# A change to a kernel

A Trainium2 kernel in raw Bass. Each change is traced through the code before it is run; then its result is given, and at the end why.

## The inputs

From the reference program:

~~~python
D_MODEL = 1024
BATCH = 1
SEQ = 1024
DEPTH = 2
GRID_W = 64
CTX_LEN = 256
D_MIX = 1024
HEAD_DIM = 64
EPS = 1e-6
A_GROUPS = 4
A_WIDTH = A_GROUPS * HEAD_DIM
CHUNK = 128
B_HEADS = 8
B_KV_HEADS = 2
B_GROUP = B_HEADS // B_KV_HEADS
B_WIDTH = B_HEADS * HEAD_DIM
B_KV_WIDTH = B_KV_HEADS * HEAD_DIM
Q_BLOCK = 128
ATTN_SCALE = HEAD_DIM ** -0.5
ROPE_THETA = 10000.0
HALF_ROT = HEAD_DIM // 2
ROPE_FREQS = HALF_ROT // 2
C_HEADS = 4
C_WIDTH = C_HEADS * HEAD_DIM
M_CHUNK = 128
F_BIAS_LO = 3.0
F_BIAS_HI = 6.0
SPLIT_SIZES = (A_WIDTH, A_WIDTH, A_WIDTH,
               B_WIDTH, B_KV_WIDTH, B_KV_WIDTH, B_WIDTH,
               C_WIDTH, C_WIDTH, C_WIDTH, C_WIDTH, C_WIDTH, 4 * C_HEADS)
D_IN = 3 * A_WIDTH + 2 * B_WIDTH + 2 * B_KV_WIDTH + 5 * C_WIDTH + 4 * C_HEADS
DEPTH_2 = 1
GLA_HEADS = 4
GLA_DK = 128
GLA_DV = 256
GLA_RANK = 16
GLA_TAU = 16.0
GLA_CHUNK = 64
GLA_QK = GLA_HEADS * GLA_DK
GLA_V = GLA_HEADS * GLA_DV
RET_HEADS = 4
RET_DK = 128
RET_DV = 256
def setup_inputs(seed=0):
    out = dict(first_inputs(seed))
    for name, value in second_inputs(seed + 1).items():
        if name != "x":
            out[name + "_2"] = value
    return out
def setup_inputs(seed=0):
    import zlib
    import numpy as np
    out = dict(_drawn_inputs(seed))
    spreads = {}
    factors = {'b_s': 8.0,
     'g_q': 8.0,
     'g_k': 8.0,
     'g_head': 5.52,
     'b_router_group_2': 3.547,
     'b_router_expert_2': 3.763}
    for name, (base, spread) in spreads.items():
        noise = np.random.default_rng([zlib.crc32(name.encode()), seed]).standard_normal(out[name].shape)
        drawn = base * np.exp(spread * noise) if base else spread * noise
        out[name] = __import__('jax').numpy.asarray(drawn.astype(out[name].dtype))
    for name, factor in factors.items():
        out[name] = (out[name] * factor).astype(out[name].dtype)
    return out
~~~

## The kernel

This version passes the check below. Parts that the changes do not touch are left out, as marked.

~~~python
from contextlib import ExitStack
import numpy as np
import concourse.bass as bass
from concourse import mybir
F32 = mybir.dt.float32
I32 = mybir.dt.int32
U32 = mybir.dt.uint32
ALU = mybir.AluOpType
ACT = mybir.ActivationFunctionType
AX = mybir.AxisListType.X
NC_T = 2
NL_T = 8
NT = NC_T + NL_T
T = NT * 128
# ... lines 15 to 24 left out
        self.sem, self.step, self.n, self.at, self.counted = sem, step, 0, {}, False
    def by(self, *key):
        self.n += self.step
        assert self.at.setdefault(key, self.n) == self.n, key
        return self.sem, self.step
    def of(self, *key):
        return self.sem, (self.at[key] if self.counted else self.at.get(key, 1))
# ... lines 32 to 38 left out
    def seq(self, e, ins):
        self.n += 1
        ins.then_inc(self.sem, 1)
        e.wait_ge(self.sem, self.n)
# ... lines 43 to 59 left out
        ins = e.matmul(out, l, r, start=(i == 0), stop=(i == n - 1))
    return ins
def turn(e, pairs, idn):
    for o, i in pairs:
        ins = e.transpose(o, i, idn)
    return ins
def tile(t):
    return slice(t * 128, (t + 1) * 128)
# ... lines 68 to 71 left out
        self.arena, self.at = arena, 0
# ... lines 73 to 84 left out
def lockstep(units):
    units = list(units)
    while units:
        units = [u for u in units if next(u, units) is not units]
def rounds(units):
    units = list(units)
    while units:
        units = [u for u in units if next(u, units) is not units]
# ... lines 93 to 102 left out
class Blocks:
# ... lines 104 to 106 left out
    def order(self):
# ... lines 108 to 115 left out
    before = None
# ... lines 117 to 120 left out
        before = u
    next(before, None)
    next(before, None)
def program(nc, I, out):
    with ExitStack() as ctx:
        arena = ctx.enter_context(nc.sbuf_tensor("arena", [128, ARENA], F32))
        psum = ctx.enter_context(nc.psum_tensor("psum", [128, 8, 512], F32))
# ... lines 128 to 144 left out
        P = [psum[:, i, :] for i in range(8)]
# ... lines 146 to 151 left out
        vo, ao, go = own("vector_step"), own("scalar_step"), own("gpsimd_step")
# ... lines 153 to 161 left out
        al = Arena(arena)
        ident, ones, sel4, bsel, small = al(128), al(128), al(4, 128), al(128), al(64)
# ... lines 164 to 190 left out
        def weight(name, cols):
            return wslot[wat[name]][:, 0:8 * cols].rearrange("p (k n) -> p k n", k=8)
        def load_w(e, name, src, cols, freed=None):
            if freed is not None:
                e.wait_ge(*freed)
            e.dma_start(weight(name, cols), src).then_inc(*w_in_[wat[name]].by(name))
        def w_ready(name):
            return w_in_[wat[name]].of(name)
        proj, turned, prod = signal("pe_projected"), signal("pe_turned"), signal("pe_multiplied")
        acop, aexp, arst = signal("a_copied"), signal("a_exponentials"), signal("a_rstd")
        vsta, vcop, vmul = signal("v_statistics"), signal("v_copied"), signal("v_products")
# ... lines 202 to 226 left out
        def pe_block(e, f, n, i):
            pair, wk, w, T = f.sets[n]
# ... lines 229 to 304 left out
        def v_weight_sums(e, wk, w, T, plain, freed=None):
# ... lines 306 to 310 left out
            e.tensor_tensor(T[0], w[:, lo, R], w[:, lo, L], ALU.subtract).then_inc(*wsum.by(wk, 1))
# ... lines 312 to 315 left out
            e.tensor_tensor(T[1], w[:, hi, R], T[0], ALU.subtract).then_inc(*wsum.by(wk, 2))
# ... lines 317 to 320 left out
            e.tensor_tensor(T[2], w[:, hi, L], T[1], ALU.subtract).then_inc(*wsum.by(wk, 4))
# ... lines 322 to 370 left out
        def a_setup(e):
            e.wait_ge(*cv_in.of(1))
            e.wait_ge(*vmul.of("eps"))
            for i in range(2):
                if i:
                    e.wait_ge(*vmul.of("silu", 0))
                e.activation(ctmp, cvec[:, i], ACT.Exp, scale=-1.0).then_inc(*aexp.by("silu", i))
# ... lines 378 to 412 left out
        def pe_ada_turn(e, n, g, mrow, bank, copied):
            e.wait_ge(*copied.of("ada", n, g))
            turn(e, [(bank[:, tile(j)], mrow[:, j, :]) for j in range(4)], ident).then_inc(*turned.by("ada", n, g))
# ... lines 416 to 421 left out
        al.at = top
# ... lines 423 to 427 left out
        al.at = keep + 18212
        n_ss = al(NT)
        bc1, bu2, bu3 = al(256), al(256), al(256)
        al.at = keep + 9252
# ... lines 432 to 490 left out
        def a_norm_stats(e, t):
            e.wait_ge(*rows_in[t].of("in", 0))
            ao.seq(e, e.activation(xnT[:, :, tile(t)], Y[:, t, :].rearrange("p (k x) -> p k x", k=8), ACT.Square,
                                   accum_out=n_ss[:, t:t + 1]))
# ... lines 495 to 514 left out
        al.at = keep
# ... lines 516 to 529 left out
        def pe_gm_tile(e, l, t):
            w0, w1 = weight(("in", l, 0), 512), weight(("in", l, 1), 512)
            full = t in tiles_of(l)
            c0 = 0 if full else 256
# ... lines 534 to 697 left out
        def v_gm_tile(e, l, t):
            x_ = vu[:, t % 4, :]
            v4 = x_[:, 0:256].rearrange("p (g d) -> p g d", g=4)
            t1, t2, t3, t4, st = t1a[:, t % 2, :], t2a[:, t % 2, :], t3a[:, t % 2, :], t4a[:, t % 2, :], sta[:, t % 2, :]
# ... lines 702 to 742 left out
            e.tensor_reduce(st[:, 4:8], q4, AX, ALU.add).then_inc(*vsta.by("gm", l, t))
            yield
            e.wait_ge(*arst.of("gm", l, t))
            e.tensor_tensor(v4, v4, bc(st[:, 4:8], 64), ALU.mult).then_inc(*vmul.by("gmn", l, t))
# ... lines 747 to 764 left out
        def v_gm(e, l):
# ... lines 766 to 772 left out
            gates, units = [v_weight_sums(e, ("in", l, g), weight(("in", l, g), 512), parts(bT[g]),
# ... lines 774 to 821 left out
        al.at = keep
        KV, kT, qT = al(NT, 256), al(2, T), al(4, T)
# ... lines 824 to 848 left out
        def k_before(l, t, step):
            order = [u for p in k_order(l) for u in (2 * p, 2 * p + 1)]
# ... lines 851 to 854 left out
        def z_before(l, t):
            order = [qk_pair(l, n) for n, k in enumerate(qk_sets(l)) if k[0] == "z"]
# ... lines 857 to 948 left out
        def pe_qk_turns(e, l, n):
            for p in turns_in(l, n)[0]:
                for t in (2 * p, 2 * p + 1):
# ... lines 952 to 954 left out
                    turn(e, [(P[2 + t % 2][:, tile(g)], kds[:, k_slot(l, t), g, :]) for g in range(2)], ident
                         ).then_inc(*turned.by("k", l, t))
            for p in turns_in(l, n)[1]:
                for t in (2 * p, 2 * p + 1):
                    e.wait_ge(*vmul.of("qk", l, t, "q"))
                    if t - 2 in tiles_of(l):
                        e.wait_ge(*acop.of("qT", l, t - 2))
                    turn(e, [(P[4 + t % 2][:, tile(j)], qs[:, t % 4, tile(j)]) for j in range(4)], ident
                         ).then_inc(*turned.by("q", l, t))
        def a_qk_turns(e, l, n):
# ... lines 965 to 967 left out
                    e.activation(kT[:, :, tile(t)], P[2 + t % 2][:, 0:256].rearrange("p (g t) -> p g t", g=2),
                                 ACT.Copy).then_inc(*acop.by("kT", l, t))
# ... lines 970 to 976 stand in the diff
        def gate_of(l, kind, t):
            if kind == "s" and t in late_gates(l):
# ... lines 979 to 987 left out
        def a_gate(e, l, kind, t):
            x, y = gate_of(l, kind, t)
            gate_whole(e, l, kind, t)
            order = [(k, u) for k, j, gen in qk_sets(l) if k != "q" for u in (2 * qk_pairs(l)[j], 2 * qk_pairs(l)[j] + 1)]
            older = [g for g in order[:order.index((kind, t))] if g[1] % 2 == t % 2]
# ... lines 993 to 999 left out
        def a_qk(e, l):
            f = qk_blocks(l)
            N = len(f.sets)
            def norm(t, kind):
                st = qk_parts(l, t, kind)[4]
                e.wait_ge(*vsta.of("qk", l, t, kind))
                a_inv_root(e, st, 64).then_inc(*arst.by("qk", l, t, kind))
# ... lines 1007 to 1027 left out
        def g_qk(e, l, first):
# ... lines 1029 to 1046 left out
            def rotate(t, kind):
                n, x_, y_, z_, st = qk_parts(l, t, kind)
# ... lines 1049 to 1104 left out
        def v_qk(e, l, sums):
# ... lines 1106 to 1108 left out
            def xyz(t, kind):
                n, x_, y_, z_, st = qk_parts(l, t, kind)
# ... lines 1111 to 1117 left out
            def scaled(ts, kind):
                for t in ts:
                    x3, y3, st, n = xyz(t, kind)
                    e.wait_ge(*arst.of("qk", l, t, kind))
                    e.tensor_tensor(x3, x3, bc(st, 64), ALU.mult).then_inc(*vsta.by("qks", l, t, kind))
            def gained(ts, kind):
                for t in ts:
                    x3, y3, st, n = xyz(t, kind)
# ... lines 1126 to 1128 left out
            def turned_in(ts, kind):
                for t in ts:
                    if t >= NC_T:
                        x3, y3, st, n = xyz(t, kind)
                        e.wait_ge(*vsta.of("qkn", l, t, kind))
                        e.tensor_tensor(y3, x3, mid(rope[:, t - NC_T, 0:64], n), ALU.mult).then_inc(*vsta.by("qky", l, t, kind))
            def added(ts, kind):
                for t in ts:
                    if t >= NC_T:
                        n, x_, y_, z_, st = qk_parts(l, t, kind)
# ... lines 1139 to 1200 left out
                    pass
        al.at = mark
        Pm, PT, sts = al(2, 2 * T), al(7, 512), al(6, 8)
# ... lines 1204 to 1210 stand in the diff
            return NC_T if att_units(l)[u][0] < NC_T else NT
        def ada_step(l, u):
            ng, step, at = (8, 4, 2) if l == 0 else (12, 2, 4)
            return (u - at) // step if u >= at and (u - at) % step == 0 and (u - at) // step < ng else None
# ... lines 1215 to 1224 left out
        def copied_P(l, u, g):
            return (vcop if g in P_ON_V else acop).of("PT", l, u, g)
        def PT_of(l, u, g):
            return PT[:, (sum(att_tiles(l, i) // 2 for i in range(u)) + g) % 7, :]
        def att_scores(l, u, r):
            if att_tiles(l, u) == NT:
                return S5[:, r * T:(r + 1) * T]
            return P[3 * r + u % 2][:, 0:NC_T * 128]
        def score_parts(l, u):
            if att_tiles(l, u) < NT:
                return [(0, 0, 256), (1, 0, 256)]
            return [(0, 1024, 1280), (1, 256, 768), (0, 0, 512), (1, 768, 1280), (0, 512, 1024), (1, 0, 256)]
        def att_ring(l):
            units, order = att_units(l), []
# ... lines 1239 to 1250 stand in the diff
                    order.append(("mod", mul))
            return order
        def att_bank(l, *user):
            return P[5 + att_ring(l).index(user) % 3]
        def ring_read(l, user):
            kind = user[0]
            if kind == "values":
                return acop.of("values", l, user[1])
# ... lines 1259 to 1262 left out
            if kind == "out":
                return vmul.of("att", l, user[1])
            return vmul.of("ada", *ada_later(l)[user[1]])
        def pe_att(e, l):
            units, ring = att_units(l), att_ring(l)
            def take(*user):
                i = ring.index(user)
# ... lines 1270 to 1272 left out
            def scores(u):
                t, h = units[u]
                n = att_tiles(l, u) * 128
                if u == 0:
# ... lines 1277 to 1279 left out
                    e.wait_ge(*acop.of("qT", l, NT - 1))
                    e.wait_ge(*acop.of("kT", l, 2 * k_order(l)[-1] + 1))
                elif n == T:
                    e.wait_ge(*aexp.of("att", l, u - 1, 0))
                elif u >= 2:
                    e.wait_ge(*aexp.of("att", l, u - 2, 0))
                for r, a_, b_ in score_parts(l, u):
                    if (r, a_, n) == (1, 0, T):
# ... lines 1288 to 1294 stand in the diff
                b, ng = take("values", w), att_tiles(l, w) // 2
                for g in range(ng):
                    e.wait_ge(*copied_P(l, w, g))
                    for j in range(2):
                        ins = e.matmul(b[64 * j:64 * j + 64, 0:256],
                                       KV[:, 2 * g + j, 128 + 64 * (h // 4):192 + 64 * (h // 4)],
                                       PT_of(l, w, g)[:, 256 * j:256 * j + 256], start=(g == 0), stop=(g == ng - 1))
                ins.then_inc(*prod.by("values", l, w))
            def turn_P(v, g):
                b, n = take("P", v, g), att_tiles(l, v) * 128
                turn(e, [(b[:, tile(2 * j + r)], Pm[:, v % 2, r * n + (2 * g + j) * 128:r * n + (2 * g + j + 1) * 128])
                         for j in range(2) for r in range(2)], ident).then_inc(*turned.by("P", l, v, g))
            def turn_values(w):
                b = take("out", w)
                e.wait_ge(*acop.of("values", l, w))
                turn(e, [(b[:, tile(r)], Of[:, 2 * (w % 2) + r, :]) for r in range(2)], ident).then_inc(*turned.by("values", l, w))
            for u in range(len(units) + 2):
                v, w, mul = u - 1, u - 2, ada_step(l, u)
                if u < len(units):
                    scores(u)
# ... lines 1315 to 1328 stand in the diff
                    pe_ada_turn(e, *ada_later(l)[mul], mrow1, take("mod", mul), acop)
        def v_att(e, l):
            units, last = att_units(l), None
            for u in range(len(units) + 2):
# ... lines 1333 to 1355 stand in the diff
                        if g < att_tiles(l, v) // 2:
                            e.wait_ge(*turned.of("P", l, v, g))
                            e.tensor_copy(PT_of(l, v, g), att_bank(l, "P", v, g)).then_inc(*vcop.by("PT", l, v, g))
                if w >= 0:
                    t, h = units[w]
                    st = sts[:, w % 6, :]
                    e.wait_ge(*aexp.of("att", l, w, 0))
                    vo.seq(e, e.reciprocal(st[:, 6:8], st[:, 4:6]))
                    e.wait_ge(*turned.of("values", l, w))
                    if last:
                        e.wait_ge(*last)
                    y4 = att_bank(l, "out", w)[:, 0:256].rearrange("p (r k d) -> p r k d", r=2, k=2)
                    e.tensor_reduce(att2, y4.rearrange("p r k d -> p r d k"), AX, ALU.add).then_inc(*vmul.by("att", l, w))
                    e.wait_ge(*vmul.of("att", l, w))
                    for r in range(2):
                        yv = Y[:, t, 256 + 64 * (h + r):320 + 64 * (h + r)]
                        ins = e.scalar_tensor_tensor(yv, att2[:, r, :], st[:, 6 + r:7 + r], yv, ALU.mult, ALU.mult)
# ... lines 1373 to 1378 left out
                if mul is not None:
                    v_ada_mod(e, *ada_later(l)[mul], att_bank(l, "mod", mul))
        def a_att(e, l):
# ... lines 1382 to 1387 stand in the diff
                        if u > 1 and r:
# ... lines 1389 to 1409 stand in the diff
                    for t in late_gates(l):
                        a_gate_exp(e, l, "s", t)
        al.at = keep
        qT2, Cst = al(2, T), al(2, NT, 130)
# ... lines 1414 to 1418 left out
        LILF, B_, M_ = al(2, T), al(T), al(T)
# ... lines 1420 to 1423 left out
        al.at = chunk_end
# ... lines 1425 to 1430 left out
        al.at = top
        yT = al(8, T)
# ... lines 1433 to 1528 left out
        def pe_ml_keys(e, l, p):
# ... lines 1530 to 1535 left out
            turn(e, [(P[4 + p % 2][:, tile(j)], kc(t)[:, j, :]) for j in range(2)], ident).then_inc(*turned.by("mlk", l, t))
# ... lines 1537 to 1640 left out
        def pe_gate_cols(e, l):
# ... lines 1642 to 1646 left out
            turn(e, [(cols_bank(c), stack[:, tile(c)]) for c in range(NT)], ident).then_inc(*turned.by("cols", l))
# ... lines 1648 to 1855 left out
        def v_gate_diag(e, l, n):
# ... lines 1857 to 1860 left out
            for q in range(2):
# ... lines 1862 to 1864 left out
                e.tensor_tensor(dg[:, q], mid(ident, 4), bc(cols, 128), ALU.mult).then_inc(*vsta.by("gate_row", l, n, q))
# ... lines 1866 to 1886 left out
        def pe_out(e, l):
            w = [weight(("out", l, g), 512) for g in range(2)]
            ts, us = tiles_of(l), normed(l)
            N, c0 = len(ts), tile(ts[0])
# ... lines 1891 to 1946 left out
            turn(e, [(P[4][:, tile(j)], Y[:, ts[0], tile(j)]) for j in range(4)], ident).then_inc(*turned.by("yab", l, 0))
            e.wait_ge(*acop.of("gate_row", l, len(gates_of(l)) - 1, 0))
            turn(e, [(P[2][:, tile(j)], Y[:, ts[0], tile(4 + j)]) for j in range(2)], ident).then_inc(*turned.by("yab", l, 1))
# ... lines 1950 to 1965 left out
            turn(e, [(P[5][:, tile(2 + j)], Y[:, ts[0], tile(6 + j)]) for j in range(2)], ident).then_inc(*turned.by("yc", l))
# ... lines 1967 to 1995 left out
        def a_out(e, l):
# ... lines 1997 to 2003 left out
            def stats(key, t, src, s_):
# ... lines 2005 to 2007 left out
                e.activation(sqo, src, ACT.Square, accum_out=s_).then_inc(*arst.by(key + "s", l, t))
# ... lines 2009 to 2124 left out
        al.at = top
        xnT_2 = al(8, T)
# ... lines 2127 to 2133 left out
            vo.seq(e, e.tensor_tensor(AF, AF, nf, ALU.mult))
        al.at = work
        BF, BB, VT, KT, QT = [0, 0], [0, 0], [0, 0], [0, 0], [0, 0]
# ... lines 2137 to 2143 stand in the diff
        early = al.at
        WLR, bz, LRT, wlr8 = al(2, 128), al(8), al(T), al(8, 32)
        assert early >= out_end
        QK = wslot[wat[("gg", 0)]][:, 2048:4096].rearrange("p (a b c) -> p a b c", a=2, b=2)
        gnr = sel4[:, 0:2, :].rearrange("p a b -> p (a b)")
        COLS3 = [(0, 512), (512, 1024), (1024, T)]
# ... lines 2150 to 2165 left out
        NEXT_TILE = [0, 1] + [4 * f - 2 for f in range(2, NT)], [4 * f + 4 for f in range(NT)]
        NEXT_BACK = [2 * n + 17 for n in range(NT - 1)], [19, 21, 24, 26, 29, 31, 34, 36, 39]
        def due(g, slots, after=0):
            return [(h, i) for h in range(4) for i, s in enumerate(slots) if SLOTS * h + s + after == g]
        def due_next(g, slots, after=0):
            first, later = slots
            return ([(0, i) for i, s in enumerate(first) if s + after == g + FIRST] +
                    [(h, i) for h in range(1, 4) for i, s in enumerate(later) if SLOTS * (h - 1) + s + after == g])
        def gla_slots():
            return range(-FIRST, 4 * SLOTS + 6)
        def back_order():
            return list(range(NC_T))[::-1] + list(range(NC_T, NT))[::-1]
        def sp_gla_weights(e, h):
            load_w(e, ("gla", h), I["w_gla"][h], 512,
                   proj.of("out", 1, NT - 1, 0) if h == 1 else proj.of("gla", h - 2, NT - 1))
# ... lines 2181 to 2193 left out
        def sp_gla(e):
# ... lines 2195 to 2213 left out
            e.dma_start(OT[:, 0:6, :], OTD).then_inc(*ot_in.by("gla"))
# ... lines 2215 to 2235 left out
        def pe_gla_z(e, h, i):
            d, n = divmod(i, 3)
            a_, b_ = COLS3[n]
# ... lines 2239 to 2246 left out
            e.matmul(z_bank(h, i)[:, 0:b_ - a_], WLR[:, d, :], LRT[:, a_:b_], start=True, stop=True).then_inc(*proj.by("z", h, i))
# ... lines 2248 to 2253 left out
        def a_gla_soft(e, h, i):
# ... lines 2255 to 2262 left out
            elif n == 1:
                ao.seq(e, e.activation(E, E, ACT.Exp, scale=-1.0))
            else:
                e.activation(E, E, ACT.Ln, bias=1.0).then_inc(*aexp.by("soft", h, d))
        def v_gla_decay(e, h, i):
            d, n = divmod(i, 3)
            b_ = (BF, BB)[d][h % 2]
            if n == 0:
                e.wait_ge(*aexp.of("soft", h, d))
                vo.seq(e, e.tensor_scalar(b_, b_, 0.0, 0.0625, ALU.min, ALU.mult))
                vo.seq(e, e.scalar_tensor_tensor(E, E, -0.0625, b_, ALU.mult, ALU.add))
                return
            for c in range(5 * n - 5, 5 * n):
                v_, e_ = b_[:, tile(c)], E[:, tile(c)]
# ... lines 2277 to 2285 left out
        def a_gla_end(e, h, i):
            b_, order = BB[h % 2], back_order()
            if i == 0:
                a_gla_dec(e, h, 1)
            for n in range(5 * i, min(5 * i + 5, NT - 1)):
# ... lines 2291 to 2310 stand in the diff
            return P[6] if t == 6 else P[2 if t % 2 and t < 7 else 7]
        def pe_gla_bgm(e, t, q):
            w = weight(("bgm", 0), 512)
# ... lines 2314 to 2320 stand in the diff
                    e.wait_ge(*acop.of("bgm", 4 if t == 7 else t - 2))
            for k in (2 * q, 2 * q + 1):
                ins = e.matmul(bgm_bank(t), xnT_2[:, k, tile(NC_T + t)], w[:, k, :], start=(k == 0), stop=(k == 7))
            if q == 3:
                ins.then_inc(*proj.by("merge_m", "bg", 0, t))
        def a_gla_bgm(e, t):
            e.wait_ge(*proj.of("merge_m", "bg", 0, t))
# ... lines 2328 to 2363 stand in the diff
            e.wait_ge(*vmul.of("kdb", h, n))
            if n or h:
                e.wait_ge(*vsta.of("back", *((h, n - 1) if n else (h - 1, NT - 2))))
            turn(e, [(P[5][:, 0:128], E[:, tile(c)])], ident).then_inc(*turned.by("kdb", h, n))
# ... lines 2368 to 2370 left out
        def pe_gla_back(e, h, n):
            e.wait_ge(*acop.of("kdb", h, n))
            e.matmul(P[5][:, 256:512], KDB[:, n % 2, :], VT[h % 2][:, back_order()[n], :], start=True, stop=True
                     ).then_inc(*prod.by("back", h, n))
        def v_gla_back(e, h, n):
            c, dst = back_order()[n], back_state(h, n + 1)
# ... lines 2377 to 2383 left out
        def a_gla_forth_end(e, h, c):
            b_ = BF[h % 2]
# ... lines 2386 to 2391 left out
            e.activation(KF[:, c % 2, :], b_[:, tile(c)], ACT.Exp, scale=-1.0, bias=b_[:, 128 * c + 127:128 * c + 128]
                         ).then_inc(*aexp.by("kdf", h, c))
        def v_gla_kdf(e, h, c):
            e.wait_ge(*aexp.of("kdf", h, c))
            e.tensor_tensor(KF[:, c % 2, :], KF[:, c % 2, :], KT[h % 2][:, tile(c)], ALU.mult).then_inc(*vmul.by("kdf", h, c))
        def pe_gla_kdf(e, h, c):
# ... lines 2398 to 2404 left out
            turn(e, [(P[4][:, 0:128], KF[:, c % 2, :])], ident).then_inc(*turned.by("kdf", h, c))
# ... lines 2406 to 2408 left out
        def pe_gla_forth(e, h, c):
            e.wait_ge(*acop.of("kdf", h, c))
            e.matmul(P[4][:, 256:512], KDF[:, c % 2, :], VT[h % 2][:, c, :], start=True, stop=True).then_inc(*prod.by("forth", h, c))
# ... lines 2412 to 2457 left out
            e.wait_ge(*aexp.of("level", h, hf, n))
            e.tensor_tensor(ak, ak, gla_half(h, hf)[3], ALU.mult).then_inc(*vmul.by("levelk", h, hf, n))
# ... lines 2460 to 2472 stand in the diff
                    ins = e.matmul(P[0][:, tile(c)], kh[:, tile(c)], qh[:, tile(c)], start=True, stop=True)
                ins.then_inc(*prod.by("diagonal", h, hf))
# ... lines 2475 to 2563 left out
        def a_gla_square(e, h, c):
# ... lines 2565 to 2570 left out
            e.activation(tm[:, c % 2, :], P[3][:, 0:256], ACT.Square, accum_out=s1).then_inc(*arst.by("gla_ss", h, c))
# ... lines 2572 to 2580 left out
        def pe_gla_out_turn(e, h, c):
# ... lines 2582 to 2585 left out
            turn(e, [(P[4][:, tile(j)], tm[:, c % 2, tile(j)]) for j in range(2)], ident).then_inc(*turned.by("gla_o", h, c))
# ... lines 2587 to 2607 left out
        def pe_gla(e):
            for g in gla_slots():
# ... lines 2610 to 2617 left out
                for h, i in due_next(g, NEXT_Z):
# ... lines 2619 to 2625 left out
                for h, n in due_next(g, NEXT_BACK, 1):
                    pe_gla_back(e, h, n)
                for h, c in due(g, AT_FORTH):
                    pe_gla_kdf(e, h, c)
                for h, n in due_next(g, NEXT_BACK):
# ... lines 2631 to 2638 stand in the diff
                    if g == 3 * SLOTS + s:
                        a_gla_bgm(e, t)
                for h, f in due_next(g, NEXT_TILE):
# ... lines 2642 to 2653 left out
                for h, i in due_next(g, NEXT_SOFT):
                    a_gla_soft(e, h, i)
                for h, i in due_next(g, NEXT_E):
# ... lines 2657 to 2661 left out
                for h, i in due_next(g, NEXT_Z):
# ... lines 2663 to 2665 left out
                for h, c in due(g, AT_FORTH):
                    a_gla_kdf(e, h, c)
                for h, n in due_next(g, NEXT_BACK):
# ... lines 2669 to 2675 stand in the diff
                        v_gla_levelk(e, h, s // 8, s % 8 - 1)
                for h, s in due(g, AT_LEVEL, -3):
                    if s % 8:
                        v_gla_differences(e, h, s // 8, s % 8 - 1)
                for h, n in due_next(g, NEXT_BACK, -1):
# ... lines 2681 to 2685 left out
                for h, i in due_next(g, NEXT_DECAY):
# ... lines 2687 to 2695 left out
                for h, n in due_next(g, NEXT_BACK, 1):
# ... lines 2697 to 2711 left out
        al.at = ret_work
        sgg = al(2, 512)
        zg6 = al(512)
        al.at = ret_work + 3584
        mTg, mSg = al(3, 4, 256), al(4, 4, 128)
        gslot = raw_z + [zg6, arena[:, ret_work + 11320:ret_work + 11832]]
        al.at = ret_work
# ... lines 2719 to 2732 left out
        def merge_blocks(name):
            every_set = merge_sets(name)
            T, S = (mTg, mSg) if name == "bg" else (mTr, mSr)
# ... lines 2736 to 2740 left out
            def first(e, i):
                if name == "bg" and i == 1:
                    e.wait_ge(*ot_in.of("gla"))
# ... lines 2744 to 2867 left out
        def v_merge(e, name):
            f, tmp = merge_blocks(name), sgg if name == "bg" else sgr
            T = mTg if name == "bg" else mTr
# ... lines 2871 to 2920 left out
        def g_merge(e, name):
# ... lines 2922 to 2937 left out
            if name == "bg":
                e.wait_ge(*ot_in.of("gla"))
# ... lines 2940 to 2944 left out
        al.at = ret_work
# ... lines 2946 to 2953 left out
        def sp_ret(e, h):
# ... lines 2955 to 2969 left out
            for p in range(NC_T, NT):
                if p >= NC_T + 2:
                    e.wait_ge(*vmul.of("ret_rope", h, p - 2))
                e.dma_start(rope2[:, p % 2, :], I["k_rope2"][:, back_order()[p] - NC_T, :]).then_inc(*rope_in[p % 2].by(h, p))
        def pe_ret_in(e, h):
            w, order = weight(("ret", h), 512), back_order()
            e.wait_ge(*w_ready(("ret", h)))
            for p in range(NT + 1):
                if p < NT:
                    c0 = 0 if p >= NC_T else 128
# ... lines 2980 to 3002 left out
        def a_ret_in(e, h):
            order = back_order()
# ... lines 3005 to 3027 left out
        def v_ret_in(e, h):
            order = back_order()
            vo.seq(e, e.memset(Sfr[:, 0, :], 0.0))
            for p in range(NT + 1):
                i = p % 2
                if p < NT:
                    e.wait_ge(*acop.of("ret", h, p))
                    e.tensor_copy(Vr[:, order[p], :], P[i][:, 256:512]).then_inc(*vcop.by("ret", h, p))
# ... lines 3036 to 3050 left out
        def g_ret_in(e, h):
            order = back_order()
# ... lines 3053 to 3085 left out
        def v_ret_back(e, h, n):
            order = back_order()
# ... lines 3088 to 3111 left out
        def pe_ret_gate(e, h, c):
# ... lines 3113 to 3117 left out
            mm(e, P[5][:, 0:256], [(xnT_2[:, k, tile(c)], wg[:, k, :]) for k in range(8)]).then_inc(*proj.by("rg", h, c))
        def pe_ret_turn(e, h, c):
# ... lines 3120 to 3123 left out
            turn(e, [(P[6 + i][:, tile(j)], tmr[:, i, tile(j)]) for j in range(2)], ident).then_inc(*turned.by("ret_o", h, c))
# ... lines 3125 to 3178 left out
        def a_ret_out(e, h):
            for c in range(NC_T, NT):
# ... lines 3181 to 3194 left out
                e.activation(o_, P[2 + i][:, 0:256], ACT.Copy, accum_out=s1).then_inc(*acop.by("ret_o", h, c))
# ... lines 3196 to 3200 left out
                e.activation(ty, o_, ACT.Square, accum_out=s2).then_inc(*arst.by("ret_ss", h, c))
# ... lines 3202 to 3235 left out
        al.at = ret_work
        al.at = ret_work + 1024
# ... lines 3238 to 3309 left out
        def a_out2(e):
            for t in range(NL_T + 1):
# ... lines 3312 to 3322 left out
                if t < NL_T:
# ... lines 3324 to 3329 left out
                    e.activation(sq2, XO[:, t, :], ACT.Square, accum_out=s_).then_inc(*arst.by("out2s", t))
# ... lines 3331 to 3342 left out
        def v_out2(e):
            e.tensor_tensor(foldl, ident[:, 0:36], ident[:, 64:100], ALU.add).then_inc(*vsta.by("foldl"))
# ... lines 3345 to 3412 left out
        al.at = ret_work
# ... lines 3414 to 3417 left out
        al.at = ret_work + 4104
# ... lines 3419 to 3424 left out
        al.at = late + 512
        em, em2, OH, MS, lgT, foldl = al(8, 32), al(8, 32), al(2, 8, 32), al(8, 32), al(128), al(36)
        assert al.at <= ret_work + 8192
        al.at = ret_work
# ... lines 3429 to 3467 left out
        def a_route(e):
# ... lines 3469 to 3479 left out
            for i in range(4):
# ... lines 3481 to 3484 left out
                e.activation(s_, s_, ACT.Relu, bias=1.0, scale=-1.0).then_inc(*acop.by("masks", i))
# ... lines 3486 to 3517 left out
        def v_route(e):
# ... lines 3519 to 3530 left out
            r_, e_, x_, b_, q_, s_, g_, d_, row, z_ = [pj[:, n, :] for n in range(10)]
# ... lines 3532 to 3664 left out
        def pe_hidden(e, n):
# ... lines 3666 to 3669 left out
            turn(e, [(b[:, tile(f)], hd[i][:, tile(f)]) for f in range(2)], ident).then_inc(*turned.by("hidden", n))
# ... lines 3671 to 3696 left out
        def a_turn(e, n):
# ... lines 3698 to 3700 left out
            for j in range(4):
                ins = e.activation(xb[n % 2][:, j, :], P[0][:, tile(j)], ACT.Identity, bias=MOD2[:, 24 + j, 0:1],
                                   scale=AF[:, j:j + 1])
            ins.then_inc(*acop.by("x", n))
        def a_experts(e):
            a_turn(e, 0)
            a_turn(e, 1)
            for n in range(NB + 1):
                if n < NB:
# ... lines 3710 to 3712 left out
                    e.activation(sg[n % 2], P[2 + n % 2][:, 0:256], ACT.Exp, scale=-1.0).then_inc(*aexp.by("up", n))
# ... lines 3714 to 3768 left out
        def a_final(e):
            for i in range(NL_T + 2):
                if i < NL_T:
                    e.wait_ge(*y1_in[i].of(i))
                    e.activation(Yc[:, i, :], Yc[:, i, :], ACT.Copy, scale=w12[:, 0, i:i + 1]).then_inc(*acop.by("first", i))
# ... lines 3774 to 4072 left out
~~~

## The check

Each version is built for the chip and then run in the instruction-level simulator with its race detector on. The run must end, and the outputs must be finite and agree with the reference within bounds. A version can fail by a data race, a semaphore race, a deadlock, NaN or inf, wrong values, a read of memory that it has not written, or a refusal by the build. The simulator fills memory that was never written with NaN and refuses most reads of bytes that still belong to an earlier tile.

## Change 1, to the kernel above

~~~diff
--- before.py
+++ after.py
@@ -970,7 +970,7 @@
             for p in turns_in(l, n)[1]:
                 for t in (2 * p, 2 * p + 1):
                     e.wait_ge(*turned.of("q", l, t))
-                    e.activation(qT[:, :, tile(t)], P[4 + t % 2].rearrange("p (g t) -> p g t", g=4), ACT.Copy
+                    e.activation(qT[:, :, tile(t)], P[4 + t % 2].rearrange("p (g t) -> p g t", g=4), ACT.Copy, scale=-0.125
                                  ).then_inc(*acop.by("qT", l, t))
         def late_gates(l):
             return [2 * qk_pairs(l)[-1] + i for i in (1, 0)]
@@ -1204,7 +1204,7 @@
         mrow1, Of, pad1 = KV[:, 0:4, 0:128], KV[:, 4:8, 0:128], KV[:, 8:10, 0:128]
         att2 = sel4[:, 0, :].rearrange("p (r d) -> p r d", r=2)
         S5 = psum[:, 0:5, :].rearrange("p b n -> p (b n)")
-        P_ON_V = (0, 1, 3)
+        P_ON_V = (1, 3)
         def att_units(l):
             return [(t, h) for t in tiles_of(l) for h in range(0, 8, 2)]
         def att_tiles(l, u):
@@ -1239,12 +1239,13 @@
             for u in range(len(units) + 2):
                 v, w = u - 1, u - 2
                 mul = ada_step(l, u)
+                ng = att_tiles(l, v) // 2 if 0 <= v < len(units) else 0
+                order += [("P", v, g) for g in range(min(2, ng))]
                 if 0 <= w < len(units):
                     order.append(("values", w))
                 if mul is not None:
                     order.append(("row", mul))
-                if 0 <= v < len(units):
-                    order += [("P", v, g) for g in range(att_tiles(l, v) // 2)]
+                order += [("P", v, g) for g in range(2, ng)]
                 if 0 <= w < len(units):
                     order.append(("out", w))
                 if mul is not None:
@@ -1288,7 +1289,7 @@
                         e.wait_ge(*prod.of("scores", l, u, 0, T))
                     ins = e.matmul(att_scores(l, u, r)[:, a_:b_], qT[64 * r:64 * r + 64, h // 2, tile(t)],
                                    kT[64 * r:64 * r + 64, h // 4, a_:b_], start=True, stop=True)
-                    if (r, b_) in ((0, T), (0, n - 256), (1, 256), (1, T)) or n < T:
+                    if (r, b_) in ((0, T), (0, 1024), (1, 256), (1, 768), (1, T)) or n < T:
                         ins.then_inc(*prod.by("scores", l, u, r, b_))
             def values(w):
                 t, h = units[w]
@@ -1315,14 +1316,17 @@
                 if u == 0:
                     for who in ("v", "a", "g"):
                         e.wait_ge(*met[who].of(("qk", l)))
+                ng = att_tiles(l, v) // 2 if 0 <= v < len(units) else 0
+                if ng:
+                    e.wait_ge(*aexp.of("att", l, v, 0))
+                for g in range(min(2, ng)):
+                    turn_P(v, g)
                 if 0 <= w < len(units):
                     values(w)
                 if mul is not None:
                     pe_ada(e, *ada_later(l)[mul], pad1, take("row", mul))
-                if 0 <= v < len(units):
-                    e.wait_ge(*aexp.of("att", l, v, 0))
-                    for g in range(att_tiles(l, v) // 2):
-                        turn_P(v, g)
+                for g in range(2, ng):
+                    turn_P(v, g)
                 if 0 <= w < len(units):
                     turn_values(w)
                 if mul is not None:
@@ -1333,23 +1337,21 @@
                 if u < len(units):
                     st = sts[:, u % 6, :]
                     if att_tiles(l, u) == NT:
+                        e.wait_ge(*prod.of("scores", l, u, 1, 768))
+                        e.tensor_reduce(st[:, 3:4], S5[:, 1536:2048], AX, ALU.min)
                         e.wait_ge(*prod.of("scores", l, u, 1, T))
-                        vo.seq(e, e.tensor_reduce(st[:, 3:4], S5[:, 1536:2560], AX, ALU.max))
+                        e.tensor_reduce(st[:, 6:7], S5[:, 2048:2560], AX, ALU.min)
+                        e.wait_ge(*prod.of("scores", l, u, 1, 256))
                         e.wait_ge(*prod.of("scores", l, u, 0, 1024))
-                        e.wait_ge(*prod.of("scores", l, u, 1, 256))
-                        vo.seq(e, e.tensor_reduce(st[:, 0:2], P[2].rearrange("p (r n) -> p r n", r=2), AX, ALU.max))
+                        vo.seq(e, e.tensor_reduce(st[:, 0:2], P[2].rearrange("p (r n) -> p r n", r=2), AX, ALU.min))
+                        e.tensor_scalar(st[:, 3:4], st[:, 3:4], st[:, 6:7], st[:, 1:2], ALU.min, ALU.min
+                                        ).then_inc(*vsta.by("att", l, u, 1))
+                        vo.seq(e, e.tensor_reduce(st[:, 2:3], S5[:, 0:1024], AX, ALU.min))
+                        e.tensor_scalar(st[:, 2:3], st[:, 2:3], st[:, 0:1], None, ALU.min).then_inc(*vsta.by("att", l, u, 0))
+                    else:
                         for r in (1, 0):
-                            if r == 0:
-                                vo.seq(e, e.tensor_reduce(st[:, 2:3], S5[:, 0:1024], AX, ALU.max))
-                            e.tensor_scalar(st[:, 2 + r:3 + r], st[:, 2 + r:3 + r], st[:, r:r + 1], -0.125, ALU.max, ALU.mult
-                                            ).then_inc(*vsta.by("att", l, u, r))
-                    else:
-                        e.wait_ge(*prod.of("scores", l, u, 0, 256))
-                        e.wait_ge(*prod.of("scores", l, u, 1, 256))
-                        for r in (1, 0):
-                            vo.seq(e, e.tensor_reduce(st[:, 2 + r:3 + r], att_scores(l, u, r), AX, ALU.max))
-                            e.tensor_scalar(st[:, 2 + r:3 + r], st[:, 2 + r:3 + r], -0.125, None, ALU.mult
-                                            ).then_inc(*vsta.by("att", l, u, r))
+                            e.wait_ge(*prod.of("scores", l, u, r, 256))
+                            e.tensor_reduce(st[:, 2 + r:3 + r], att_scores(l, u, r), AX, ALU.min).then_inc(*vsta.by("att", l, u, r))
                 v, w, mul = u - 1, u - 2, ada_step(l, u)
                 if 0 <= v < len(units):
                     for g in P_ON_V:
@@ -1382,6 +1384,10 @@
             units = att_units(l)
             for u in range(len(units) + 2):
                 v, w, mul = u - 1, u - 2, ada_step(l, u)
+                groups = [g for g in range(att_tiles(l, v) // 2) if g not in P_ON_V] if 0 <= v < len(units) else []
+                for g in groups[0:1]:
+                    e.wait_ge(*turned.of("P", l, v, g))
+                    e.activation(PT_of(l, v, g), att_bank(l, "P", v, g), ACT.Copy).then_inc(*acop.by("PT", l, v, g))
                 for r in (1, 0):
                     if u < len(units):
                         n, st = att_tiles(l, u) * 128, sts[:, u % 6, :]
@@ -1389,21 +1395,19 @@
                             e.wait_ge(*turned.of("P", l, u - 2, att_tiles(l, u - 2) // 2 - 1))
                         e.wait_ge(*vsta.of("att", l, u, r))
                         e.activation(Pm[:, u % 2, r * n:(r + 1) * n], att_scores(l, u, r), ACT.Exp, bias=st[:, 2 + r:3 + r],
-                                     scale=0.125, accum_out=st[:, 4 + r:5 + r]).then_inc(*aexp.by("att", l, u, r))
-                    if r and w >= 0:
-                        e.wait_ge(*prod.of("values", l, w))
-                        if w > 1:
-                            e.wait_ge(*turned.of("values", l, w - 2))
-                        e.activation(Of[:, 2 * (w % 2):2 * (w % 2) + 2, :],
-                                     att_bank(l, "values", w)[:, 0:256].rearrange("p (r q) -> p r q", r=2), ACT.Copy
-                                     ).then_inc(*acop.by("values", l, w))
+                                     scale=-1.0, accum_out=st[:, 4 + r:5 + r]).then_inc(*aexp.by("att", l, u, r))
+                if w >= 0:
+                    e.wait_ge(*prod.of("values", l, w))
+                    if w > 1:
+                        e.wait_ge(*turned.of("values", l, w - 2))
+                    e.activation(Of[:, 2 * (w % 2):2 * (w % 2) + 2, :],
+                                 att_bank(l, "values", w)[:, 0:256].rearrange("p (r q) -> p r q", r=2), ACT.Copy
+                                 ).then_inc(*acop.by("values", l, w))
                 if mul is not None:
                     a_ada_row(e, *ada_later(l)[mul], mrow1, att_bank(l, "row", mul))
-                if 0 <= v < len(units):
-                    for g in range(att_tiles(l, v) // 2):
-                        if g not in P_ON_V:
-                            e.wait_ge(*turned.of("P", l, v, g))
-                            e.activation(PT_of(l, v, g), att_bank(l, "P", v, g), ACT.Copy).then_inc(*acop.by("PT", l, v, g))
+                for g in groups[1:]:
+                    e.wait_ge(*turned.of("P", l, v, g))
+                    e.activation(PT_of(l, v, g), att_bank(l, "P", v, g), ACT.Copy).then_inc(*acop.by("PT", l, v, g))
                 if u in (1, 2):
                     a_gate(e, l, "s", late_gates(l)[u - 1])
                 elif u == 3:
@@ -2137,7 +2141,8 @@
         for i in range(2):
             BF[i], BB[i], VT[i], KT[i], QT[i] = al(T), al(T), al(NT, 256), al(T), al(NL_T * 128)
             if i == 0:
-                tmb, ost = al(2, 256), al(2, 256)
+                al.at += 512
+                ost = al(2, 256)
         E, KF, KDF, KDB = al(T), al(2, 128), al(2, 128), al(2, 128)
         Sb, Sc, Sf, QF, acc = al(2, NL_T, 256), al(256), al(2, 256), al(2, 512), al(2, 512)
         tm, gg, gz, dec, gst = al(2, 256), al(2, 256), al(2, 256), al(2, 2, NT), al(8)
@@ -2291,20 +2296,33 @@
                 c = order[n]
                 ins = e.activation(E[:, tile(c)], b_[:, tile(c)], ACT.Exp, scale=-1.0, bias=b_[:, 128 * c:128 * c + 1])
             ins.then_inc(*aexp.by("end", h, i))
+        GLA_UNITS = [("k", 0), ("v", 0), ("k", 2), ("v", 8), ("v", 6), ("k", 1), ("v", 4), ("v", 2), ("q", 1), ("q", 2)]
+        def key_unit(c):
+            return GLA_UNITS.index(("k", 0 if c < NC_T else 1 if c < NC_T + 4 else 2))
+        def unit_tokens(i):
+            return slice(0, 128 * NC_T) if i == 0 else slice(128 * NC_T + 512 * (i - 1), 128 * NC_T + 512 * i)
+        def gla_copied(h, f):
+            return (vcop if GLA_UNITS[f][0] == "k" else acop).of("gla", h, f)
         def tile_bank(f):
             return P[7 if f % 2 else 2]
         def pe_gla_tile(e, h, f, q):
-            t, w = back_order()[f], weight(("gla", h), 512)
-            c0 = 0 if t >= NC_T else 128
+            (kind, i), w, b = GLA_UNITS[f], weight(("gla", h), 512), tile_bank(f)
             if q == 0:
                 if f == 0:
                     e.wait_ge(*w_ready(("gla", h)))
                 if f >= 2:
-                    e.wait_ge(*vcop.of("gla", h, f - 2))
+                    e.wait_ge(*gla_copied(h, f - 2))
                 elif h:
-                    e.wait_ge(*vcop.of("gla", h - 1, NT - 2 + f))
-            for k in (2 * q, 2 * q + 1):
-                ins = e.matmul(tile_bank(f)[:, c0:512], xnT_2[:, k, tile(t)], w[:, k, c0:512], start=(k == 0), stop=(k == 7))
+                    e.wait_ge(*gla_copied(h - 1, NT - 2 + f))
+            if kind == "v":
+                j = q // 2
+                for k in range(4 * (q % 2), 4 * (q % 2) + 4):
+                    ins = e.matmul(b[:, 256 * j:256 * j + 256], xnT_2[:, k, tile(i + j)], w[:, k, 256:512], start=(k == 0), stop=(k == 7))
+            else:
+                ts = unit_tokens(i)
+                for k in (2 * q, 2 * q + 1):
+                    ins = e.matmul(b[:, 0:ts.stop - ts.start], w[:, k, tile(0 if kind == "q" else 1)], xnT_2[:, k, ts],
+                                   start=(k == 0), stop=(k == 7))
             if q == 3:
                 ins.then_inc(*proj.by("gla", h, f))
         def bgm_bank(t):
@@ -2314,7 +2332,7 @@
             if q == 0:
                 if t < 2:
                     e.wait_ge(*w_ready(("bgm", 0)))
-                    e.wait_ge(*vcop.of("gla", 3, NT - 1 - t))
+                    e.wait_ge(*gla_copied(3, NT - 1 - t))
                 elif t == 6:
                     e.wait_ge(*acop.of("gg", 3, 3))
                 else:
@@ -2328,36 +2346,29 @@
             e.wait_ge(*prod.of("gla_o", 2, NT - 1))
             e.activation(raw_z[t], bgm_bank(t), ACT.Copy).then_inc(*acop.by("bgm", t))
         def a_gla_tile(e, h, f):
-            t, b = back_order()[f], tile_bank(f)
+            (kind, i), b = GLA_UNITS[f], tile_bank(f)
+            if kind == "k":
+                return
             e.wait_ge(*proj.of("gla", h, f))
-            e.activation(VT[h % 2][:, t, :], b[:, 256:512], ACT.Copy)
-            if f >= 2:
-                e.wait_ge(*turned.of("gla", h, f - 2))
-            elif h:
-                e.wait_ge(*turned.of("gla", h - 1, NT - 2 + f))
-            ins = e.activation(tmb[:, f % 2, 128:256], b[:, 128:256], ACT.Copy)
-            if t >= NC_T:
-                ins = e.activation(tmb[:, f % 2, 0:128], b[:, 0:128], ACT.Copy, scale=float(128 ** -0.5))
+            if kind == "v":
+                ins = e.activation(VT[h % 2][:, i:i + 2, :], b.rearrange("p (t d) -> p t d", t=2), ACT.Copy)
+            else:
+                ins = e.activation(QT[h % 2][:, 512 * (i - 1):512 * i], b, ACT.Copy, scale=float(128 ** -0.5))
             ins.then_inc(*acop.by("gla", h, f))
-        def pe_gla_turn(e, h, f):
-            t, b = back_order()[f], tile_bank(f)
-            e.wait_ge(*acop.of("gla", h, f))
-            turn(e, [(b[:, tile(1)], tmb[:, f % 2, 128:256])] +
-                 ([(b[:, tile(0)], tmb[:, f % 2, 0:128])] if t >= NC_T else []), ident).then_inc(*turned.by("gla", h, f))
         def v_gla_tile(e, h, f):
-            t, b = back_order()[f], tile_bank(f)
-            e.wait_ge(*turned.of("gla", h, f))
-            ins = e.tensor_copy(KT[h % 2][:, tile(t)], b[:, tile(1)])
-            if t >= NC_T:
-                ins = e.tensor_copy(QT[h % 2][:, tile(t - NC_T)], b[:, tile(0)])
-            ins.then_inc(*vcop.by("gla", h, f))
+            (kind, i), b = GLA_UNITS[f], tile_bank(f)
+            if kind != "k":
+                return
+            ts = unit_tokens(i)
+            e.wait_ge(*proj.of("gla", h, f))
+            e.tensor_copy(KT[h % 2][:, ts], b[:, 0:ts.stop - ts.start]).then_inc(*vcop.by("gla", h, f))
         def back_state(h, n):
             c = back_order()[n]
             return Sc if c < NC_T else Sb[:, h % 2, c - NC_T, :]
         def v_gla_kdb(e, h, n):
             c = back_order()[n]
             e.wait_ge(*aexp.of("end", h, n // 5))
-            e.wait_ge(*vcop.of("gla", h, n))
+            e.wait_ge(*vcop.of("gla", h, key_unit(c)))
             e.tensor_tensor(E[:, tile(c)], E[:, tile(c)], KT[h % 2][:, tile(c)], ALU.mult).then_inc(*vmul.by("kdb", h, n))
         def pe_gla_kdb(e, h, n):
             c = back_order()[n]
@@ -2460,13 +2471,14 @@
         def g_gla_levelq(e, h, hf, n):
             aq = QK[:, n % 2, 0, :]
             e.wait_ge(*aexp.of("level", h, hf, n))
-            e.wait_ge(*vcop.of("gla", h, NT - 1))
+            e.wait_ge(*acop.of("gla", h, NT - 1))
             e.tensor_tensor(aq, aq, gla_half(h, hf)[2], ALU.mult).then_inc(*gmul.by("level", h, hf, n))
         def pe_gla_scores(e, h, s):
             hf, n = s // 8, s % 8 - 1
             bfh, bbh, qh, kh, ac3 = gla_half(h, hf)
             if n < 0:
-                e.wait_ge(*vcop.of("gla", h, NT - 1))
+                e.wait_ge(*vcop.of("gla", h, key_unit(NC_T)))
+                e.wait_ge(*acop.of("gla", h, NT - 1))
                 if hf or h:
                     e.wait_ge(*vmul.of("level", *((h, 0) if hf else (h - 1, 1)), 5))
                 for c in range(4):
@@ -2631,8 +2643,6 @@
                     pe_gla_kdb(e, h, n)
                 for h, i in due(g, AT_OUT):
                     pe_gla_out(e, h, NC_T + i)
-                for h, f in due_next(g, NEXT_TILE, 1):
-                    pe_gla_turn(e, h, f)
         def a_gla(e):
             for g in gla_slots():
                 for t, s in enumerate(AT_BGM_COPY):
@@ -2669,7 +2679,7 @@
                     a_gla_kdb(e, h, n)
         def v_gla(e):
             for g in gla_slots():
-                for h, f in due_next(g, NEXT_TILE, 2):
+                for h, f in due_next(g, NEXT_TILE):
                     v_gla_tile(e, h, f)
                 for h, s in due(g, AT_LEVEL, -1):
                     if s % 8:
~~~

### Trace

1. Diff inventory.
 - `qT` copy gains `scale=-0.125`.
 - `P_ON_V` drops 0, so group 0 moves to ScalarE.
 - `att_ring` and `pe_att` put P groups 0 and 1 before `values` and `row` (banks P5 to P7).
 - The scores increments gain (1,768).
 - `v_att` uses `min` over three column ranges, with `st[:, 6:7]` as scratch.
 - `a_att` copies group 0 first, uses exp scale -1.0, and copies `values` after both exps.
 - In GLA, `tmb` and its transposes go, and ten `GLA_UNITS` write KT (VectorE), VT and QT (ScalarE) from banks P2/P7.
 - The waits of kdb, levelq, scores and bgm are renamed, and `v_gla_tile` moves from slot +2 to +0.

2. Sign algebra. Scores become s' = -0.125·q·k. The minimum of s' is -max(0.125·q·k). The exponential gives exp(-s' + min s') = exp(0.125·q·k - max), the same softmax. Both branches leave `st[:, 2+r]` as a plain minimum, so the dropped `-0.125` multiply is not needed twice. The printed reader of `qT` is the score matmul.

3. Score columns against banks, n = 1280. Row 1 starts at S5 column 1280.
 - Part (1,256,768) is 1536 to 2048, exactly bank 3.
 - (1,768,1280) is bank 4.
 - (0,1024,1280) and (1,0,256) share bank 2.
 - (0,0,512) and (0,512,1024) are banks 0 and 1.
 
 Does VectorE read a bank that TensorE still writes? Bank 3 is read after (1,768), and no later part touches it. Bank 4 is read after (1,T). Bank 2 is read after (1,256), the last part, which also covers banks 0 and 1. Increment keys in order are (0,1280), (1,768), (1,1280), (0,1024), (1,256), so every awaited key exists. For n = 256, `or n < T` signals both rows.

4. Could ScalarE and VectorE meet in a bank? Exp r=1 reads banks 2 to 4 after `vsta` (u,1), whose `tensor_scalar` follows all reads of those banks. VectorE then reads only banks 0 and 1. Exp r=0 waits for `vsta` (u,0). The next full unit's scores wait for `aexp` (u,0), which follows both.

5. Same-engine reads. The reduces into `st[:, 3:4]` and `st[:, 6:7]` carry no increment. The third reduce is under `vo.seq`, and the `tensor_scalar` reads all three results after that wait. The Trainium skill's TensorE page calls the VectorE queue strict FIFO. Its VectorE page warns that a bare read-after-write is stale, and says a semaphore or one intervening DVE op removes it. The wait on a later op's completion supplies that here. The next reduce into `st[:, 2:3]` is also sequenced before its reader. Is `st[:, 6:7]` live? `reciprocal` writes it only at iteration u+2, after the scratch was consumed, and the slot's former user u-6 finished on VectorE at u-4.

6. Ring order. PE takes P0, P1, values, row, P2 to P4, out, mod. The ring lists the same order. With ng = 1 it is P0, values, row, out, mod. The slot wait inside `take` is not printed; reuse distance is three by `% 3`.

7. Deadlock over the ring, middle trip without `row`, and none in the trip before.
 - P0(v) reuses P3(v-1), copied by VectorE in its previous trip. P1 reuses P4(v-1), copied by ScalarE in its previous trip. `values` reuses out(w-1), read on VectorE's previous trip.
 - P2 needs P0's copy, now at the top of ScalarE's trip.
 - P3 needs P1's copy, which VectorE does after the reduces of u, whose scores PE issued first.
 - P4 needs the `values` copy, behind exp(u,0). That exp needs only VectorE's reduces and turned P(u-2, last), from PE's previous trip.
 - out needs P2's copy, after `values` on ScalarE.
 
 With `row`: row needs P0, P2 needs P1, P3 needs values, P4 needs row, out needs P2, mod needs P3. None points forward. Small units, where the trip before had no `row`: P0 reuses P0(v-1), values reuses values(w-1), out reuses out(w-1), all from the previous trip. With row, out needs P0(v) and mod needs values(w), both earlier in ScalarE's trip.

8. PT slots, modulo 7. For ng = 5, P0(v) and P1(v) overwrite groups 3 and 4 of v-2, read by `values(w-1)` in the previous PE trip. P2 to P4 overwrite groups 0 to 2 of v-1, read by `values(w)`, which PE issues before turning P2. Matmuls complete in program order, so `turned` for P2 covers it. Boundary in layer 0: unit 9's P0 and P1 (indices 13, 14) overwrite 6 and 7. `values(7)` ran at u = 9, before u = 10.

9. The early P turns read `Pm` after `aexp` (v,0). Exp(u,1) still waits for turned P(u-2, last). `Of` keeps its turned-values wait for w-2. `copied_P` follows the new `P_ON_V` automatically.

10. GLA shapes. k units: 0 covers tokens 0:256, 1 covers 256:768, 2 covers 768:1280. v units cover tiles 0, 8, 6, 4, 2, each with its successor. q units fill QT 0:512 and 512:1024. That is ten units, equal to NT. lhsT is w columns `tile(1)` for k and `tile(0)` for q, as the old bank columns were, and the output is feature by token, so no transpose is needed. For v, the j = 0 chain ends (k = 7 at q = 1) before j = 1 starts, so the second start clearing the bank's bits harms nothing.

11. Bank reuse: unit f waits for `gla_copied(h, f-2)`. The k units increment `vcop`; v and q increment `acop`; one reader per bank. Across heads, f = 0 and 1 wait for units 8 and 9, both q. For bgm, t = 0 uses P7 and waits for unit 9, and t = 1 uses P2 and waits for unit 8.

12. Does `pe_gla_back` read VT too early? It waits only for `acop` kdb. ScalarE order in later heads puts v8 at slot 16 before n = 2 at 24, v6 at 20 before 29, v4 at 28 before 34, and v2 at 32 before 39. In head 0: 10 before 21, 14 before 25, 22 before 29, 26 before 33. v0 at 8 or 1 precedes 19 or 17. All hold, with ScalarE in FIFO order.

13. KT: kdb waits for its `key_unit`, and units 0, 2, 5 sit at slots 4, 12, 24, before the kdb at 18, 23, 33. Scores wait for unit 5, later on `vcop` than unit 2, and for `acop` 9 for QT. levelq waits for `acop` 9. Unprinted QF code may read QT; those lines are left out.

14. Removed waits: `turned` gla guarded `tmb`, which is gone. WAR on KT/VT two heads back: the copies wait for `proj`. The earliest is at slot 4 of head h-1, and the slot range shows a tail of at most 5. The slot-4 write touches only context keys, the next is at 8. Old readers of context KT are early in their head. `al.at += 512` keeps all offsets.

15. Does moving `v_gla_tile` to slot +0 block? ScalarE already waited for the same `proj` at that slot. Whether PE needs same-slot VectorE work before that projection lies in unprinted lines.

16. Weighing: no fault follows from the printed lines. The riskiest new access is P2's copy over the PT slot of v-1, closed by `values(w)` preceding `for g in range(2, ng): turn_P(v, g)`. Residual risk is in the unprinted GLA slots and QT readers. The forecast is a pass.

Verdict before the run: it passes the check (chance of passing: 82 in 100).

### Result

The version passed the check. It also gave the right result on a Trainium2 chip.

## Why change 1 passed

A near version failed with a data race:

~~~text
PsumBankConflict: PSUM bank conflict (core 0): Activation READ(psum) and the earlier DVE READ(psum) both use PSUM bank 2, partitions 0-31, and nothing orders them: the earlier instruction is DVE instruction #580 and engine Activation is only synchronized with DVE instructions through #579.
Prior Instruction I-19632 : DVE TensorReduce wait:S[pe_multiplied]>=36 out=[dt.float32@arena_set+53090:[[53200, 128], [1, 1]]] in=[dt.float32@psum_set:[[4096, 128], [1, 1280]]] op=AluOpType.min axis=AxisListType.X  update:S[v_statistics]++1
[cut]
~~~

From that version to this one (the hunks that bear on the fault; 3 others are left out):

~~~diff
--- before.py
+++ after.py
@@ -1339,13 +1339,14 @@
                     if att_tiles(l, u) == NT:
                         e.wait_ge(*prod.of("scores", l, u, 1, 768))
-                        e.tensor_reduce(st[:, 0:1], S5[:, 1536:2048], AX, ALU.min)
+                        e.tensor_reduce(st[:, 3:4], S5[:, 1536:2048], AX, ALU.min)
                         e.wait_ge(*prod.of("scores", l, u, 1, T))
-                        e.tensor_reduce(st[:, 1:2], S5[:, 2048:2560], AX, ALU.min)
+                        e.tensor_reduce(st[:, 6:7], S5[:, 2048:2560], AX, ALU.min)
                         e.wait_ge(*prod.of("scores", l, u, 1, 256))
-                        vo.seq(e, e.tensor_reduce(st[:, 3:4], S5[:, 1280:1536], AX, ALU.min))
-                        e.tensor_scalar(st[:, 3:4], st[:, 3:4], st[:, 0:1], st[:, 1:2], ALU.min, ALU.min
+                        e.wait_ge(*prod.of("scores", l, u, 0, 1024))
+                        vo.seq(e, e.tensor_reduce(st[:, 0:2], P[2].rearrange("p (r n) -> p r n", r=2), AX, ALU.min))
+                        e.tensor_scalar(st[:, 3:4], st[:, 3:4], st[:, 6:7], st[:, 1:2], ALU.min, ALU.min
                                         ).then_inc(*vsta.by("att", l, u, 1))
-                        e.wait_ge(*prod.of("scores", l, u, 0, 1024))
-                        e.tensor_reduce(st[:, 2:3], S5[:, 0:T], AX, ALU.min).then_inc(*vsta.by("att", l, u, 0))
+                        vo.seq(e, e.tensor_reduce(st[:, 2:3], S5[:, 0:1024], AX, ALU.min))
+                        e.tensor_scalar(st[:, 2:3], st[:, 2:3], st[:, 0:1], None, ALU.min).then_inc(*vsta.by("att", l, u, 0))
                     else:
                         for r in (1, 0):
~~~

The easiest place to break is bank 2. It holds row 0's columns 1024 to 1279 and row 1's first 256 scores (S5 columns 1280 to 1535). The row 1 exponential on ScalarE therefore reads bank 2 while VectorE is still finishing row 0.

The near version signalled row 1 first and then ran `e.tensor_reduce(st[:, 2:3], S5[:, 0:T], AX, ALU.min)`. The message shows that access: a min reduce over 1280 columns, DVE #580. Activation was synchronized only through #579, likely the row 1 `tensor_scalar`. The Activation instruction is not printed; it is likely the row 1 Exp.

This version waits for both rows' parts. It reduces both halves of the bank at once with `P[2].rearrange("p (r n) -> p r n", r=2)`, and only then increments `vsta.by("att", l, u, 1)`. The later row 0 reduce covers `S5[:, 0:1024]`, banks 0 and 1 only, while Exp row 1 reads banks 2 to 4. Exp row 0 waits for the second signal.

The deciding rule is that two engines may not use one bank and quadrant unordered, even for two reads at disjoint columns. It comes from the message and from the Trainium skill's PSUM page. The chip's right result is a separate run, and it agrees.

The trace in hindsight. The forecast was right. Steps 3 and 4 decided it: they place both rows in bank 2 and close the conflict with the `tensor_scalar` that follows all reads of banks 2 to 4, after which VectorE reads only banks 0 and 1. Step 1 is false in one count: "`min` over three column ranges". A full unit has four: 1536 to 2048, 2048 to 2560, bank 2, and 0 to 1024. The ring distances of step 7, the PT slots of step 8 and the GLA slots of steps 12 and 13 recount correctly. Steps 6, 13 and 15 left doubts on unprinted lines (the wait in `take`, other QT readers, PE's order before the projection); the pass settles them for this program. Step 16 named the PT slot as riskiest; the near run points to bank 2 instead.

To carry over. When a reduction over scores is split and its signals moved, list the PSUM banks each VectorE read touches after every signal and compare them with the banks the released ScalarE read touches. A bank shared by two rows must be fully read by VectorE before ScalarE's read of it is released, unless VectorE's later read of it waits for ScalarE's.
